# A change to a kernel

A Trainium2 kernel in Tile for eight cores. Each change is traced through the code before it is run; then its result is given, and at the end why.

## The inputs

From the reference program:

~~~python
D_MODEL = 4096
BATCH = 1
SEQ = 256
DEPTH = 1
CHUNK = 64
Q_BLOCK = 128
RET_HEADS = 8
RET_HEAD_DIM = 256
RET_WIDTH = RET_HEADS * RET_HEAD_DIM
FOX_HEADS = 16
FOX_HEAD_DIM = 128
FOX_WIDTH = FOX_HEADS * FOX_HEAD_DIM
N_BRANCH = 2
ROPE_BASE = 10000.0
LN_EPS = 1e-5
DEEPNORM_ALPHA = (2.0 * DEPTH) ** 0.25
DEEPNORM_BETA = (8.0 * DEPTH) ** -0.25
COL_SIZES = (RET_WIDTH, RET_WIDTH, RET_WIDTH, RET_WIDTH,
             FOX_WIDTH, FOX_WIDTH, FOX_WIDTH, FOX_WIDTH,
             FOX_HEADS, N_BRANCH * D_MODEL)
IN_COLS = 4 * RET_WIDTH + 4 * FOX_WIDTH + FOX_HEADS + N_BRANCH * D_MODEL
kernel_name = "hybrid_retention_fox_gated_deepnorm"
_first_inputs = setup_float32
_narrow_inputs = setup_float32
~~~

The reference program's inputs, by name, type and shape, before any split over the cores:

~~~text
x: bfloat16 [1, 256, 4096]
ln_in_g: bfloat16 [4096]
ln_in_b: bfloat16 [4096]
w_in: bfloat16 [1, 4096, 24592]
b_gate: bfloat16 [1, 8192]
b_forget: bfloat16 [1, 16]
ret_norm_g: bfloat16 [1, 2048]
ret_norm_b: bfloat16 [1, 2048]
w_branch_ret: bfloat16 [1, 2048, 4096]
w_branch_fox: bfloat16 [1, 2048, 4096]
w_out: bfloat16 [1, 4096, 4096]
ln_post_g: bfloat16 [1, 4096]
ln_post_b: bfloat16 [1, 4096]
~~~

## The kernel

This version passes the check below.

~~~python
import math
import numpy as np
import ml_dtypes
import concourse.bass as bass
from concourse import mybir
F32 = mybir.dt.float32
BF16 = mybir.dt.bfloat16
ALU = mybir.AluOpType
ACTF = mybir.ActivationFunctionType
AX = mybir.AxisListType
S = 256
D = 4096
EPS = 1e-5
ALPHA = 2.0 ** 0.25
GROUP = [list(range(8))]
WARM = 9
def input_shard_spec():
    eight = ("core_a", "core_b", "hbm")
    return {
        "ret_norm_g": (None, eight),
        "ret_norm_b": (None, eight),
        "w_branch_ret": (None, None, eight),
        "w_branch_fox": (None, None, eight),
        "w_out": (None, None, eight),
        "ln_post_g": (None, eight),
        "ln_post_b": (None, eight),
    }
def _tables():
    half = 128
    inv = (10000.0 ** (-np.arange(half, dtype=np.float32) / half)).astype(np.float32)
    ang = inv[:, None] * np.arange(S, dtype=np.float32)[None, :]
    rope = np.stack([np.cos(ang), np.sin(ang)], axis=1).astype(np.float32)
    h = np.arange(8, dtype=np.float64)
    lg = np.log1p(-(2.0 ** (-5.0 - h)))
    l = np.arange(S)[:, None]
    j = np.arange(S)[None, :]
    ok = (l // 64) <= (j // 64)
    dec = np.exp(lg[:, None, None] * np.abs(l - j)[None]) * ok[None] / 16.0
    dec = dec.reshape(8, 2, 128, S).transpose(0, 2, 1, 3).reshape(8, 128, 2 * S).astype(np.float32)
    p = np.arange(128)
    causal = np.where(p[None, :] <= p[:, None], 0.0, -1e30).astype(ml_dtypes.bfloat16)
    causal = np.concatenate([causal, np.eye(128, dtype=ml_dtypes.bfloat16)], axis=1)
    return rope, dec, causal
def kernel(tc, ins, outs):
    nc = tc.nc
    out = outs[0]
    rope_np, dec_np, causal_np = _tables()
    rope_d = nc.inline_tensor(rope_np, name="rope_tab")
    dec_d = nc.inline_tensor(dec_np, name="dec_tab")
    causal_d = nc.inline_tensor(causal_np, name="causal_tab")
    pid_sp = nc.sync.partition_id()
    pid_pool = nc.gpsimd.partition_id()
    x = ins["x"][:, :, :].rearrange("b s d -> (b s) d")
    w_in = ins["w_in"][:, :, :].rearrange("l k c -> (l k) c")
    w_in_v = w_in.rearrange("(j p k) c -> j p k c", j=4, p=128, k=8)
    from contextlib import ExitStack
    with ExitStack() as ctx:
        const = ctx.enter_context(tc.tile_pool(name="const", bufs=1))
        wpool = ctx.enter_context(tc.tile_pool(name="wpool", bufs=16))
        tmp = ctx.enter_context(tc.tile_pool(name="tmp", bufs=2))
        xsh = ctx.enter_context(tc.tile_pool(name="xsh", bufs=4))
        big = ctx.enter_context(tc.tile_pool(name="big", bufs=4))
        acc = ctx.enter_context(tc.tile_pool(name="acc", bufs=6, space=bass.MemoryType.PSUM))
        aux = ctx.enter_context(tc.tile_pool(name="aux", bufs=2, space=bass.MemoryType.PSUM))
        E = mybir.EngineType
        ctx.enter_context(tc.manual_schedule(engines={E.PE, E.DVE, E.Activation, E.SP}))
        pool_order = ExitStack()
        pool_order.enter_context(tc.manual_schedule(engines={E.Pool}))
        xin = [xsh.tile([128, 8, 256], BF16, name="xsh", tag="xsh") for j in range(4)]
        gcol_b = [const.tile([128, 4, 8], BF16, name=f"gcol_b{a}") for a in range(2)]
        def load_x(j, engs):
            for g in range(4):
                c0 = j * 1024 + g * 256
                src = x[:, c0:c0 + 256].rearrange("(tb i) c -> i tb c", i=32)
                engs[g % len(engs)].dma_start(out=xin[j][32 * g:32 * g + 32], in_=src)
                if j == 0 and g == 2:
                    nc.scalar.dma_start(out=gcol_b[0][:, 0], in_=gsrc[0][:, 0])
        def load_w(off, j, mul=256, cuts=(0, 8)):
            t = wpool.tile([128, 8, 256], BF16, name="wt", tag="wt")
            for a, b in zip(cuts, cuts[1:]):
                nc.sync.dma_start(out=t[:, a:b], in_=w_in_v[j, :, a:b, bass.ds(pid_sp * mul + off, 256)])
            return t
        QR, KR, VR, GR, QF, KF, VF, GF = [i * 2048 for i in range(8)]
        FL = 16384
        GT = 16400
        zero = tmp.tile([128, 512], BF16, name="zero", tag="cen")
        nc.vector.memset(zero[:], 0.0)
        ones = const.tile([128, 1], F32, name="ones")
        epsc = const.tile([128, 1], F32, name="epsc")
        nc.vector.memset(epsc[:], EPS)
        dummy = const.tile([128, 1], F32, name="dummy")
        gsrc = [ins[nm][:].rearrange("(j p k) -> p j k", j=4, p=128, k=8) for nm in ("ln_in_g", "ln_in_b")]
        wt0 = {}
        for j in range(4):
            load_x(j, [nc.sync, nc.scalar, nc.scalar, nc.gpsimd] if j == 0 else [nc.sync])
            if j == 0:
                nc.gpsimd.dma_start(out=gcol_b[1][:, 0], in_=gsrc[1][:, 0])
                nc.gpsimd.memset(ones[:], 1.0)
            if j == 1:
                for a in range(2):
                    nc.sync.dma_start(out=gcol_b[a][:, 1:4], in_=gsrc[a][:, 1:4])
            for b, off in ([(4, QF)] if j == 0 else []) + list(enumerate((QR, KR, VR, GR))):
                wt0[b, j] = load_w(off, j, cuts=(0, 2, 5, 8) if b == 4 else (0, 4, 8) if j == 0 and b < 2 else (0, 2, 8) if b == 0 else (0, 8))
        wq = {}
        for nm, off in (("qf", QF), ("kf", KF), ("vf", VF), ("gf", GF)):
            wq[nm] = [None] * 4
        dma = nc.sync.dma_start
        cb = const.tile([128, 256], BF16, name="cb")
        wq["qf"][0] = wt0[4, 0]
        rope = const.tile([128, 2, 256], F32, name="rope")
        dma(out=rope[:], in_=rope_d[:, :, :])
        wq["qf"][1] = load_w(QF, 1)
        dma(out=cb[:], in_=causal_d[:, :])
        causal, ident = cb[:, 0:128], cb[:, 128:256]
        wq["qf"][2] = load_w(QF, 2)
        wq["qf"][3] = load_w(QF, 3)
        dec = const.tile([128, 2, 256], F32, name="dec")
        rn_b = const.tile([128, 2, 2], BF16, name="rn_b")
        wf = const.tile([128, 4, 16], BF16, name="wf")
        dma(out=wf[:], in_=w_in_v[:, :, bass.ds(pid_sp, 1), FL:FL + 16].rearrange("j p o c -> p j (o c)"))
        for j in range(4):
            wq["kf"][j] = load_w(KF, j)
        dma(out=dec[:].rearrange("p a b -> p (a b)"), in_=dec_d[bass.ds(pid_sp, 1), :, :].rearrange("o p c -> (o p) c"))
        for a, nm in enumerate(("ret_norm_g", "ret_norm_b")):
            dma(out=rn_b[:, a], in_=ins[nm][:, :].rearrange("l (h p) -> p (l h)", p=128))
        bf_b = const.tile([16, 1], BF16, name="bf_b")
        dma(out=bf_b[:], in_=ins["b_forget"][:, :].rearrange("l h -> h l"))
        bg_b = const.tile([128, 2, 4], BF16, name="bg_b")
        for j in range(4):
            wq["vf"][j] = load_w(VF, j)
        for a in range(2):
            dma(out=bg_b[:, a], in_=ins["b_gate"][0, bass.ds(pid_sp * 512 + a * 4096, 512)].rearrange("(c p) -> p c", p=128))
        xown = const.tile([128, 4, 256], BF16, name="xown")
        lnin_b2 = const.tile([128, 2, 256], BF16, name="lnin_b2")
        lnp_b2 = const.tile([128, 2, 256], BF16, name="lnp_b2")
        for h in range(2):
            ph = slice(64 * h, 64 * h + 64)
            dma(out=xown[ph], in_=x[:, bass.ds(pid_sp * 512 + h * 256, 256)].rearrange("(u t) c -> t u c", u=4))
            for a in range(2):
                dma(out=lnin_b2[ph, a, :], in_=ins[("ln_in_g", "ln_in_b")[a]][bass.ds(pid_sp * 512 + h * 256, 256)].unsqueeze(0).to_broadcast([64, 256]))
                dma(out=lnp_b2[ph, a, :], in_=ins[("ln_post_g", "ln_post_b")[a]][0:1, h * 256:h * 256 + 256].to_broadcast([64, 256]))
        for j in range(4):
            wq["gf"][j] = load_w(GF, j)
        wg = {}
        for br in range(2):
            for blk in range(2):
                wg[br, blk] = [load_w(GT + br * 4096 + blk * 256, j, mul=512) for j in range(4)]
        wbr = []
        for nm in ("w_branch_ret", "w_branch_fox"):
            v = ins[nm][:, :, :].rearrange("l (q k p) c -> (l q) p k c", q=4, k=4, p=128)
            lst = []
            for q in range(4):
                t = wpool.tile([128, 4, 512], BF16, name="wt", tag="wt")
                dma(out=t[:], in_=v[q])
                lst.append(t)
            wbr.append(lst)
        wo = []
        last_loads = []
        v = ins["w_out"][:, :, :].rearrange("l (q k p) c -> (l q) p k c", q=8, k=4, p=128)
        for q in range(8):
            t = wpool.tile([128, 4, 512], BF16, name="wt", tag="wt")
            for k in ((slice(0, 2), slice(2, 4)) if q < 3 else (slice(0, 4),)):
                last_loads.append(dma(out=t[:, k], in_=v[q, :, k]))
            wo.append(t)
        yr_all = big.tile([128, 8, 512], BF16, name="big", tag="big")
        yf_all = big.tile([128, 8, 512], BF16, name="big", tag="big")
        m_all = [big.tile([128, 8, 512], BF16, name="big", tag="big") for hf in range(2)]
        bs_all = [const.tile([128, 2, 8, 9], F32, name=f"bs_all{u}") for u in range(4)]
        cc = ctx.enter_context(tc.collective(replica_groups=GROUP, shared_outs=[yr_all[:], yf_all[:], m_all[0][:], m_all[1][:], *[b[:] for b in bs_all]], sems=16))
        def gather(i, dst, src):
            inc = cc.remote_dma_broadcast_einops(dst, src, remote_sem=cc.sems[i], repeat="R p f -> S p R f")
            cc.wait_inc(cc.sems[i], inc, acquire=[dst])
        warm = aux.tile([128, 512], F32, name="warm", tag="aux")
        for i in range(WARM):
            nc.tensor.matmul(warm[:], lhsT=zero[:, 0:128], rhs=zero[:], start=True, stop=True)
        nc.tensor.matmul(warm[:, 0:256], lhsT=zero[:, 0:128], rhs=zero[:, 0:256], start=True, stop=True)
        nc.scalar.activation(out=dummy[:], in_=epsc[:], func=ACTF.Sqrt)
        gcol = const.tile([128, 32], F32, name="gcol")
        xg = [const.tile([128, 8, 258], BF16, name=f"xg{j}") for j in range(4)]
        st = const.tile([128, 2, 4, 8], F32, name="st")
        nc.gpsimd.tensor_copy(gcol[:, 0:8], gcol_b[0][:, 0])
        for a in (0, 1):
            nc.gpsimd.tensor_copy(xg[0][:, :, 256 + a], gcol_b[a][:, 0, :])
        def prepare(j):
            x32 = xin[j][:].bitcast(F32)
            plan = ("ap", "ap", "ap", "vv") if j == 0 else ("ap", "va", "pa", "pa")
            xts = {}
            def turn(k2):
                xts[k2] = tmp.tile([128, 256], F32, name="xt", tag="xt", bufs=4)
                nc.vector.transpose(out=xts[k2][:].rearrange("p (a b) -> p a b", b=32), in_=x32[:, :, k2:128:4])
            for k2 in range(4):
                if k2 not in xts:
                    turn(k2)
                if k2 == 0:
                    for kt in ((1, 2, 3) if j == 0 else (1,)):
                        turn(kt)
                if j == 1 and k2 == 0:
                    nc.gpsimd.tensor_copy(gcol[:, 8:32], gcol_b[0][:, 1:4].rearrange("p j k -> p (j k)"))
                if j > 0 and k2 == 0:
                    for a in range(2):
                        nc.gpsimd.tensor_copy(xg[j][:, :, 256 + a], gcol_b[a][:, j, :])
                xtb = xts[k2][:].bitcast(BF16).rearrange("p (t two) -> p t two", two=2)
                for par in range(2):
                    kk = k2 * 2 + par
                    g = gcol[:, j * 8 + kk:j * 8 + kk + 1]
                    o = xg[j][:, kk, 0:256]
                    who = plan[k2][par]
                    if who == "a":
                        nc.scalar.activation(out=o, in_=xtb[:, :, par], func=ACTF.Identity, scale=g)
                    else:
                        (nc.vector if who == "v" else nc.gpsimd).tensor_scalar(out=o, in0=xtb[:, :, par], scalar1=g, scalar2=0.0, op0=ALU.mult, op1=ALU.add)
            nc.vector.tensor_reduce(out=st[:, 0, j, :], in_=xin[j][:], axis=AX.X, op=ALU.add)
            for tb in range(8):
                junk = tmp.tile([128, 256], BF16, name="junk", tag="junk")
                nc.scalar.activation(out=junk[:], in_=xin[j][:, tb, :], func=ACTF.Square, accum_out=st[:, 1, j, tb:tb + 1])
        def mm_block(tiles_j, halves=2, hooks={}, j0=0):
            res = []
            for hf in range(halves):
                ps = acc.tile([128, 258], F32, name="ps", tag="acc")
                res.append(ps)
            for j in range(j0, 4):
                for kk in range(8):
                    for hf in range(halves):
                        nc.tensor.matmul(res[hf][:], lhsT=tiles_j[j][:, kk, hf * 128:hf * 128 + 128], rhs=xg[j][:, kk, :], start=(j == j0 and kk == 0), stop=(j == 3 and kk == 7))
                if j in hooks:
                    hooks[j]()
            return res
        st2 = const.tile([128, 16], F32, name="st2")
        ps0 = [acc.tile([128, 258], F32, name="ps", tag="acc") for _ in range(6)]
        raw_qf = const.tile([128, 2, 258], F32, name="raw_qf")
        raw = []
        for j in range(4):
            prepare(j)
            if j == 3:
                nc.vector.tensor_reduce(out=st2[:].rearrange("p (a t) -> p a t", a=2), in_=st[:].rearrange("p a j t -> p a t j"), axis=AX.X, op=ALU.add)
            if j == 0:
                first = [aux.tile([128, 258], F32, name="ps", tag="aux") for _ in range(2)]
                for kk in range(8):
                    for hf in range(2):
                        nc.tensor.matmul(first[hf][:], lhsT=wt0[4, 0][:, kk, hf * 128:hf * 128 + 128], rhs=xg[0][:, kk, :], start=(kk == 0), stop=(kk == 7))
                for hf in range(2):
                    nc.scalar.copy(raw_qf[:, hf, :], first[hf][:])
                ps0 += [aux.tile([128, 258], F32, name="ps", tag="aux") for _ in range(2)]
            for b in range(4):
                for kk in range(8):
                    for hf in range(2):
                        nc.tensor.matmul(ps0[b * 2 + hf][:], lhsT=wt0[b, j][:, kk, hf * 128:hf * 128 + 128], rhs=xg[j][:, kk, :], start=(j == 0 and kk == 0), stop=(j == 3 and kk == 7))
                if j == 3 and b < 3:
                    raw.append(xsh.tile([128, 2, 258], F32, name="xsh", tag="xsh"))
                    for hf in range(2):
                        nc.scalar.copy(raw[b][:, hf, :], ps0[2 * b + hf][:])
        pool_order.close()
        ms = const.tile([128, 2, 8], F32, name="ms")
        sq = const.tile([128, 8], F32, name="sq")
        bc = const.tile([128, 2, 256], F32, name="bc")
        def broadcast(a):
            nc.vector.transpose(out=bc[:, a, :], in_=ms[:, a, :].unsqueeze(2).to_broadcast([128, 8, 32]))
        for w in (64, 32):
            other = const.tile([128, 16], F32, name=f"other{w}")
            for a in range(0, 128, w):
                b = a ^ w
                nc.vector.tensor_copy(other[a:a + w], st2[b:b + w])
            nc.vector.tensor_tensor(out=st2[:], in0=st2[:], in1=other[:], op=ALU.add)
        nc.vector.tensor_scalar(out=ms[:, 0, :], in0=st2[:, 0:8], scalar1=-1.0 / 4096.0, scalar2=None, op0=ALU.mult)
        nc.vector.tensor_tensor(out=sq[:], in0=ms[:, 0, :], in1=ms[:, 0, :], op=ALU.mult)
        nc.vector.scalar_tensor_tensor(out=sq[:], in0=st2[:, 8:16], scalar=1.0 / 4096.0, in1=sq[:], op0=ALU.mult, op1=ALU.subtract)
        nc.vector.tensor_scalar(out=sq[:], in0=sq[:], scalar1=0.0, scalar2=None, op0=ALU.max)
        nc.scalar.activation(out=sq[:], in_=sq[:], func=ACTF.Sqrt, bias=epsc[:])
        broadcast(0)
        nc.vector.reciprocal(out=ms[:, 1, :], in_=sq[:])
        broadcast(1)
        NMU = bc[:, 0, :]
        RS = bc[:, 1, :]
        def then(late, early, why):
            tc.add_manual_dep(late.ins, early.ins.name, mybir.DependencyInfo(mybir.DependencyClass.Sync, mybir.DependencyReason.DATA), reason=why)
        hhl = const.tile([128, 2, 64], BF16, name="hhl")
        def residual(after):
            col = const.tile([128, 4, 2], F32, name="col")
            for g in range(4):
                pg = slice(32 * g, 32 * g + 32)
                nc.gpsimd.tensor_copy(col[pg], ms[pg].rearrange("p a (u v) -> p u a v", v=2)[:, :, :, g % 2])
            for u in range(4):
                o = hres[:, u, :]
                first = nc.gpsimd.tensor_scalar(out=o, in0=xown[:, u, :], scalar1=col[:, u, 0:1], scalar2=col[:, u, 1:2], op0=ALU.add, op1=ALU.mult)
                then(first, after, "the vector and Pool engines' turns come first")
                nc.gpsimd.tensor_tensor(out=o, in0=o, in1=lnin_b2[:, 0, :], op=ALU.mult)
                nc.gpsimd.tensor_tensor(out=o, in0=o, in1=lnin_b2[:, 1, :], op=ALU.add)
                nc.gpsimd.tensor_scalar(out=o, in0=o, scalar1=2.0 * ALPHA, scalar2=0.0, op0=ALU.mult, op1=ALU.add)
            nc.gpsimd.tensor_copy(hhl[:, 0], hres[:, 3, 192:256])
            nc.gpsimd.tensor_tensor(out=hhl[:, 1], in0=hres[:, 3, 192:256], in1=hhl[:, 0], op=ALU.subtract)
        def unfold(pss, np_=128, more=None):
            gbs, ts, out_ = [], [], []
            for i, ps in enumerate(pss):
                gb = tmp.tile([128, 2], F32, name="gb", tag="gb", bufs=6)
                if more is None:
                    nc.vector.tensor_copy(gb[:np_], ps[:np_, 256:258])
                else:
                    nc.vector.tensor_tensor(out=gb[:np_], in0=ps[:np_, 256:258], in1=more[:np_, i, 256:258], op=ALU.add)
                gbs.append(gb)
            for ps, gb in zip(pss, gbs):
                t = tmp.tile([128, 256], F32, name="t", tag="unf", bufs=3)
                nc.vector.scalar_tensor_tensor(out=t[:np_], in0=NMU[:np_], scalar=gb[:np_, 0:1], in1=ps[:np_, 0:256], op0=ALU.mult, op1=ALU.add)
                ts.append(t)
            if more is not None:
                for i, t in enumerate(ts):
                    nc.vector.tensor_tensor(out=t[:np_], in0=t[:np_], in1=more[:np_, i, 0:256], op=ALU.add)
            for t, gb in zip(ts, gbs):
                t2 = tmp.tile([128, 256], F32, name="t2", tag="unf2", bufs=3)
                nc.vector.tensor_tensor(out=t2[:np_], in0=t[:np_], in1=RS[:np_], op=ALU.mult)
                out_.append((t2, gb))
            return out_
        def biased(pss, names, dt=BF16, pool=const, more=None):
            res = []
            for (t2, gb), name in zip(unfold(pss, more=more), names):
                o = pool.tile([128, 256], dt, name=name, tag=name)
                nc.scalar.activation(out=o[:], in_=t2[:], func=ACTF.Identity, bias=gb[:, 1:2])
                res.append(o)
            return res
        def silu2(pss, names):
            un = unfold(pss)
            res, parts = [], []
            hbs = []
            for t2, gb in un:
                hb = tmp.tile([128, 1], F32, name="hb", tag="hb")
                nc.vector.tensor_scalar(out=hb[:], in0=gb[:, 1:2], scalar1=0.5, scalar2=None, op0=ALU.mult)
                hbs.append(hb)
            for (t2, gb), hb in zip(un, hbs):
                gg = tmp.tile([128, 256], F32, name="gg", tag="gg")
                nc.scalar.activation(out=gg[:], in_=t2[:], func=ACTF.Identity, bias=gb[:, 1:2])
                th = tmp.tile([128, 256], F32, name="th", tag="th")
                nc.scalar.activation(out=th[:], in_=t2[:], func=ACTF.Tanh, bias=hb[:], scale=0.5)
                parts.append((th, gg))
            def finish():
                for (th, gg), name in zip(parts, names):
                    o = const.tile([128, 256], BF16, name=name)
                    nc.vector.scalar_tensor_tensor(out=o[:], in0=th[:], scalar=1.0, in1=gg[:], op0=ALU.add, op1=ALU.mult)
                    res.append(o)
                return res
            return finish
        def rotate(ab, name):
            a, b = ab
            o = const.tile([128, 2, 256], BF16, name=name)
            C, Sn = rope[:, 0, :], rope[:, 1, :]
            uv = []
            for p, q in ((C, Sn), (Sn, C)):
                u = tmp.tile([128, 256], F32, name="u", tag="rotu")
                v = tmp.tile([128, 256], F32, name="v", tag="rotv")
                nc.gpsimd.tensor_tensor(out=v[:], in0=b[:], in1=q, op=ALU.mult)
                nc.vector.tensor_tensor(out=u[:], in0=a[:], in1=p, op=ALU.mult)
                uv.append((u, v))
            def finish():
                for half, op in enumerate((ALU.subtract, ALU.add)):
                    nc.vector.tensor_tensor(out=o[:, half, :], in0=uv[half][0][:], in1=uv[half][1][:], op=op)
                return o
            return finish
        def turned(src, o, lower=False, movers=(nc.gpsimd.tensor_copy,) * 4):
            t = tmp.tile([128, 2, 2, 4, 32], BF16, name="turn", tag="xt", bufs=4)
            if lower:
                nc.vector.memset(t[:, 0, 1], 0.0)
            for a in range(2):
                n = 1 if lower and a == 0 else 2
                nc.vector.transpose(out=t[:, a, 0:n].rearrange("p b q i -> p (b q) i"), in_=src[a][:, 0:128 * n].rearrange("p (k i) -> p k i", i=32))
            to = o.rearrange("p b (a r i) -> p r a b i", a=2, r=4)
            for r in range(4):
                for q in range(4):
                    movers[r](to[32 * q:32 * q + 32, r], t[32 * r:32 * r + 32, :, :, q, :])
        xs = tmp.tile([128, 4, 258], BF16, name="xs", tag="ya")
        for j in range(4):
            nc.gpsimd.tensor_copy(xs[:, j, :], xg[j][:, bass.ds(pid_pool, 1), :].rearrange("p o n -> p (o n)"))
        psf4 = acc.tile([128, 258], F32, name="psf4", tag="acc")
        def forget_parts():
            for j in range(4):
                nc.tensor.matmul(psf4[32 * j:32 * j + 16, :], lhsT=wf[:, j, :], rhs=xs[:, j, :], start=True, stop=True)
        psq = mm_block(wq["qf"], hooks={1: forget_parts}, j0=1)
        vrT = biased([raw[2][:, 0, :], raw[2][:, 1, :]], ("vrT0", "vrT1"))
        gfin = silu2(ps0[6:8], ("sgr0", "sgr1"))
        qab = biased([raw[0][:, 0, :], raw[0][:, 1, :]], ("rota", "rotb"), F32, tmp)
        kab = biased([raw[1][:, 0, :], raw[1][:, 1, :]], ("rota", "rotb"), F32, tmp)
        qfin = rotate(qab, "qT")
        qT = qfin()
        kfin = rotate(kab, "kT")
        kT = kfin()
        sgr = gfin()
        v_r = const.tile([128, 2, 256], BF16, name="v_r")
        psk = mm_block(wq["kf"])
        fpart = tmp.tile([16, 4, 258], F32, name="fpart", tag="cen")
        for q in range(4):
            nc.scalar.activation(out=fpart[:, q, :], in_=psf4[32 * q:32 * q + 16, :], func=ACTF.Copy)
        fs = const.tile([16, 258], F32, name="fs")
        for q in range(2):
            nc.gpsimd.tensor_tensor(out=fpart[:, 2 * q, :], in0=fpart[:, 2 * q, :], in1=fpart[:, 2 * q + 1, :], op=ALU.add)
        nc.gpsimd.tensor_tensor(out=fs[:], in0=fpart[:, 0, :], in1=fpart[:, 2, :], op=ALU.add)
        qfT = biased(psq, ("qfT0", "qfT1"), more=raw_qf)
        ((ft, fgb),) = unfold([fs], 16)
        fz = const.tile([16, 256], F32, name="fz")
        nc.vector.tensor_scalar(out=fz[:], in0=ft[0:16, :], scalar1=fgb[0:16, 1:2], scalar2=None, op0=ALU.add)
        fr = m_all[0][0:16]
        fr = fr.rearrange("p r f -> p (r f)").bitcast(F32).rearrange("p (r f) -> p r f", r=8)
        gather(15, fr, fz[:])
        for n in (4, 2, 1):
            nc.gpsimd.tensor_tensor(out=fr[:, 0:n, :], in0=fr[:, 0:n, :], in1=fr[:, n:2 * n, :], op=ALU.add)
        turned([v[:] for v in vrT], v_r[:])
        sT = const.tile([128, 2, 256], BF16, name="sT")
        for lb in range(2):
            j0 = lb * 128
            pss = acc.tile([128, 256], F32, name="pss", tag="acc")
            for dh in range(2):
                nc.tensor.matmul(pss[:, j0:256], lhsT=kT[:, dh, lb * 128:lb * 128 + 128], rhs=qT[:, dh, j0:256], start=(dh == 0), stop=(dh == 1))
            nc.vector.tensor_tensor(out=sT[:, lb, j0:256], in0=pss[:, j0:256], in1=dec[:, lb, j0:256], op=ALU.mult)
        psv = mm_block(wq["vf"])
        kfT = biased(psk, ("kfT0", "kfT1"))
        rn = const.tile([128, 2, 2], F32, name="rn")
        nc.vector.tensor_scalar(out=rn[:], in0=rn_b[:], scalar1=0.5, scalar2=None, op0=ALU.mult)
        pso = []
        for jb in range(2):
            ps = aux.tile([128, 256], F32, name="pso", tag="aux")
            for lb in range(jb + 1):
                nc.tensor.matmul(ps[:], lhsT=sT[:, lb, jb * 128:jb * 128 + 128], rhs=v_r[:, lb, :], start=(lb == 0), stop=(lb == jb))
            pso.append(ps)
        psgf = mm_block(wq["gf"])
        z = tmp.tile([16, 256], F32, name="z", tag="rotu")
        nc.vector.tensor_scalar(out=z[:], in0=fr[:, 0, :], scalar1=bf_b[:], scalar2=None, op0=ALU.add)
        za = tmp.tile([16, 256], F32, name="za", tag="rotv")
        nc.scalar.activation(out=za[:], in_=z[:], func=ACTF.Abs)
        nc.scalar.activation(out=za[:], in_=za[:], func=ACTF.Exp, scale=-1.0)
        nc.vector.tensor_scalar(out=za[:], in0=za[:], scalar1=1.0, scalar2=None, op0=ALU.add)
        nc.scalar.activation(out=za[:], in_=za[:], func=ACTF.Ln)
        yn = const.tile([128, 2, 256], BF16, name="yn")
        mv = tmp.tile([128, 2, 2], F32, name="mv", tag="mv")
        rv = tmp.tile([128, 2], F32, name="rv", tag="rv")
        bsr = [tmp.tile([128, 6], F32, name="bs", tag="bs") for _ in range(2)]
        for jb in range(2):
            nc.vector.bn_stats(out=bsr[jb][:], in_=pso[jb][:])
        for jb in range(2):
            nc.vector.bn_aggr(out=mv[:, jb, :], in_=bsr[jb][:])
        nc.scalar.activation(out=rv[:], in_=mv[:, :, 1], func=ACTF.Sqrt, bias=epsc[:])
        nc.vector.scalar_tensor_tensor(out=z[:], in0=z[:], scalar=0.0, in1=za[:], op0=ALU.min, op1=ALU.subtract)
        cum = tmp.tile([16, 256], F32, name="cum", tag="rota")
        one2 = tmp.tile([16, 256], F32, name="one2", tag="rotb")
        nc.gpsimd.memset(one2[:], 1.0)
        nc.vector.tensor_tensor_scan(out=cum[:], data0=one2[:], data1=z[:], initial=0.0, op0=ALU.mult, op1=ALU.add)
        vfT = biased(psv, ("vfT0", "vfT1"))
        nc.vector.reciprocal(out=rv[:], in_=rv[:])
        for jb in range(2):
            nc.vector.tensor_scalar(out=yn[:, jb, :], in0=pso[jb][:], scalar1=mv[:, jb, 0:1], scalar2=rv[:, jb:jb + 1], op0=ALU.subtract, op1=ALU.mult)
        ncum = tmp.tile([32, 256], F32, name="ncum", tag="rotu")
        nc.gpsimd.memset(ncum[:], 0.0)
        nc.vector.tensor_scalar(out=ncum[0:16], in0=cum[:], scalar1=-math.sqrt(128.0), scalar2=None, op0=ALU.mult)
        ncumT = tmp.tile([32, 8, 32], F32, name="ncumT", tag="rotv")
        nc.vector.transpose(out=ncumT[:].rearrange("p b h -> p (b h)"), in_=ncum[:])
        own = const.tile([128, 2, 8], F32, name="own")
        for g in range(4):
            nc.gpsimd.tensor_copy(own[32 * g:32 * g + 32], ncumT[:, :, bass.ds(pid_pool * 2, 2)].rearrange("p b h -> p h b"))
        yr = const.tile([128, 2, 256], BF16, name="yr")
        ynT = tmp.tile([128, 2, 256], BF16, name="ynT", tag="xt", bufs=4)
        turned([yn[:, jb, :] for jb in range(2)], ynT[:])
        v_f = const.tile([128, 2, 256], BF16, name="v_f")
        turned([v[:] for v in vfT], v_f[:])
        sc = 128.0 ** -0.5
        yf = const.tile([128, 2, 256], BF16, name="yf")
        pT = [const.tile([128, 2, 256], BF16, name=f"pT{h}") for h in range(2)]
        bg = const.tile([128, 2, 4], F32, name="bg")
        nc.vector.tensor_copy(bg[:], bg_b[:])
        bias = xsh.tile([128, 2, 3, 128], F32, name="xsh", tag="xsh")
        def logits_bias():
            for h in range(2):
                nc.vector.transpose(out=bias[:, h, 1:3, :].rearrange("p b k -> p (b k)"), in_=own[:, h, :].unsqueeze(2).to_broadcast([128, 8, 32]))
            for b in (0, 2):
                nc.vector.tensor_tensor(out=bias[:, :, b, :], in0=bias[:, :, max(b, 1), :], in1=causal.unsqueeze(1).to_broadcast([128, 2, 128]), op=ALU.add)
        gate = {}
        gtile = {}
        def logits_mm(h, pool, tag):
            Ls = []
            for qb in range(2):
                n = (qb + 1) * 128
                L = pool.tile([128, 256], F32, name="L", tag=tag)
                nc.tensor.matmul(L[:, 0:n], lhsT=qfT[h][:, qb * 128:qb * 128 + 128], rhs=kfT[h][:, 0:n], start=True, stop=True)
                Ls.append(L)
            return Ls
        def softmax(h, Ls):
            mx = [tmp.tile([128, 1], F32, name="mx", tag="mx") for _ in range(2)]
            sm = [tmp.tile([128, 1], F32, name="sm", tag="sm") for _ in range(2)]
            rs = [tmp.tile([128, 1], F32, name="rs", tag="rs") for _ in range(2)]
            pe = [tmp.tile([128, 256], F32, name="pe", tag="xt", bufs=4) for _ in range(2)]
            pb = [tmp.tile([128, 256], BF16, name="pb", tag="pb") for _ in range(2)]
            for qb in range(2):
                n = (qb + 1) * 128
                nc.vector.tensor_tensor_reduce(out=pe[qb][:, 0:n], in0=Ls[qb][:, 0:n], in1=bias[:, h, qb:2 * qb + 1, :].rearrange("p b k -> p (b k)"), scale=1.0, scalar=-3e38, op0=ALU.add, op1=ALU.max, accum_out=mx[qb][:])
            for qb in range(2):
                nc.vector.tensor_scalar(out=mx[qb][:], in0=mx[qb][:], scalar1=-sc, scalar2=None, op0=ALU.mult)
            for qb in range(2):
                n = (qb + 1) * 128
                nc.scalar.activation(out=pe[qb][:, 0:n], in_=pe[qb][:, 0:n], func=ACTF.Exp, bias=mx[qb][:], scale=sc, accum_out=sm[qb][:])
            for qb in range(2):
                nc.vector.reciprocal(out=rs[qb][:], in_=sm[qb][:])
            for qb in range(2):
                n = (qb + 1) * 128
                nc.vector.tensor_scalar(out=pb[qb][:, 0:n], in0=pe[qb][:, 0:n], scalar1=rs[qb][:], scalar2=0.5, op0=ALU.mult, op1=ALU.mult)
            return pb
        def weigh(h):
            pso = aux.tile([128, 256], F32, name="pso2", tag="aux")
            for qb in range(2):
                for kb in range(qb + 1):
                    nc.tensor.matmul(pso[:, qb * 128:qb * 128 + 128], lhsT=v_f[:, kb, h * 128:h * 128 + 128], rhs=pT[h][:, kb, qb * 128:qb * 128 + 128], start=(kb == 0), stop=(kb == qb), skip_group_check=True)
            nc.vector.tensor_tensor(out=yf[:, h, :], in0=pso[:], in1=sgf[h][:], op=ALU.mult)
        def gate_evac(br, blk, psx):
            if br not in gtile:
                gtile[br] = xsh.tile([128, 4, 256], F32, name="xsh", tag="xsh")
            un = unfold(psx)
            hbs = []
            for i in range(2):
                hb = tmp.tile([128, 1], F32, name="hb", tag="hb")
                nc.vector.tensor_scalar(out=hb[:], in0=un[i][1][:, 1:2], scalar1=bg[:, br, blk * 2 + i:blk * 2 + i + 1], scalar2=0.5, op0=ALU.add, op1=ALU.mult)
                hbs.append(hb)
            for i in range(2):
                c = blk * 2 + i
                gate[br, c] = gtile[br][:, c, :]
                last = nc.scalar.activation(out=gate[br, c], in_=un[i][0][:], func=ACTF.Tanh, bias=hbs[i][:], scale=0.5)
            return last
        ps00 = mm_block(wg[0, 0])
        logits_bias()
        sgf = silu2(psgf, ("sgf0", "sgf1"))()
        hres = xsh.tile([128, 4, 256], F32, name="xsh", tag="xsh")
        L0 = logits_mm(0, acc, "acc")
        gate_evac(0, 0, ps00)
        for eh in range(2):
            ya = tmp.tile([128, 256], F32, name="ya", tag="ya")
            nc.vector.tensor_scalar(out=ya[:], in0=ynT[:, eh, :], scalar1=rn[:, 0, eh:eh + 1], scalar2=rn[:, 1, eh:eh + 1], op0=ALU.mult, op1=ALU.add)
            nc.vector.tensor_tensor(out=yr[:, eh, :], in0=ya[:], in1=sgr[eh][:], op=ALU.mult)
        gather(0, yr_all[:], yr[:].rearrange("p a t -> p (a t)"))
        L1 = logits_mm(1, aux, "aux")
        ps01 = mm_block(wg[0, 1])
        turned([p[:] for p in softmax(0, L0)], pT[0][:], lower=True)
        turned([p[:] for p in softmax(1, L1)], pT[1][:], lower=True, movers=(nc.vector.tensor_copy, nc.vector.tensor_copy, nc.scalar.copy, nc.scalar.copy))
        ps10 = mm_block(wg[1, 0], hooks={1: lambda: (weigh(0), weigh(1))})
        gather(1, yf_all[:], yf[:].rearrange("p a t -> p (a t)"))
        last = gate_evac(0, 1, ps01)
        then(last_loads[2], last, "exchange ahead of the weights")
        residual(last)
        gate_evac(1, 0, ps10)
        ps11 = mm_block(wg[1, 1])
        ysrc = (yr_all, yf_all)
        for hf in range(2):
            mine = const.tile([128, 4, 128], BF16, name=f"mine{hf}")
            def branch(br, c):
                ps = acc.tile([128, 128], F32, name="pbr", tag="acc")
                for kt in range(16):
                    R, a = kt // 2, kt % 2
                    nc.tensor.matmul(ps[:], lhsT=wbr[br][kt // 4][:, kt % 4, c * 128:c * 128 + 128], rhs=ysrc[br][:, R, a * 256 + hf * 128:a * 256 + hf * 128 + 128], start=(kt == 0), stop=(kt == 15))
                return ps
            order = [(0, 0), (0, 1), (0, 2), (0, 3), (1, 0), (1, 1), (1, 2), (1, 3)] if hf == 0 else [(br, c) for c in range(4) for br in range(2)]
            held = {}
            for br, c in order:
                held[br, c] = branch(br, c)
                if hf == 0 and (br, c) == (0, 0):
                    gate_evac(1, 1, ps11)
                if br == 0:
                    continue
                ma = tmp.tile([128, 128], F32, name="ma", tag="ma")
                mb = tmp.tile([128, 128], F32, name="mb", tag="mb")
                nc.vector.scalar_tensor_tensor(out=ma[:], in0=gate[0, c][:, hf * 128:hf * 128 + 128], scalar=1.0, in1=held[0, c][:], op0=ALU.add, op1=ALU.mult)
                nc.vector.scalar_tensor_tensor(out=mb[:], in0=gate[1, c][:, hf * 128:hf * 128 + 128], scalar=1.0, in1=held[1, c][:], op0=ALU.add, op1=ALU.mult)
                made = nc.vector.tensor_tensor(out=mine[:, c, :], in0=ma[:], in1=mb[:], op=ALU.add)
            gather(2 + hf, m_all[hf][:], mine[:].rearrange("p a t -> p (a t)"))
            if hf == 0:
                for load in last_loads[-2:]:
                    then(load, made, "exchange ahead of the last weights")
        land = [t[:].rearrange("p r f -> p (r f)")[:, 2048 * i:2048 * i + 2048].rearrange("p (r f) -> p r f", r=8) for t in (yr_all, yf_all) for i in range(2)]
        nc.scalar.activation(out=dummy[:], in_=epsc[:], func=ACTF.Ln)
        eps4 = const.tile([128, 1], F32, name="eps4")
        nc.vector.memset(eps4[:], 4.0 * EPS)
        rr = xsh.tile([128, 4, 256], F32, name="xsh", tag="xsh")
        def share_stats(u, bs):
            sem = cc.sems[4 + u]
            inc = cc.remote_dma_broadcast_einops(bs_all[u][:, 0], bs[:], remote_sem=sem, repeat="R p f -> S p R f")
            for h in range(2):
                inc += cc.remote_dma_broadcast_einops(bs_all[u][64 - 64 * h:128 - 64 * h, 1], bs[64 * h:64 * h + 64], remote_sem=sem, repeat="R p f -> S p R f")
            cc.wait_inc(sem, inc, acquire=[bs_all[u][:]])
        with tc.manual_schedule(engines={E.Pool}):
            for u in range(4):
                r = rr[:, u, :]
                bs = const.tile([128, 9], F32, name=f"bsl{u}")
                b0 = const.tile([128, 6], F32, name=f"bs0{u}")
                nc.vector.memset(bs[:, 0:1], 192.0)
                for i, sl in enumerate((slice(0, 192), slice(192, 256))):
                    ps = acc.tile([128, sl.stop - sl.start], F32, name="po", tag="acc")
                    last = u == 3 and i == 1
                    for s in range(2 if last else 0):
                        for h in range(2):
                            nc.tensor.matmul(ps[64 * h:64 * h + 64, :], lhsT=ident[:, 64 * h:64 * h + 64], rhs=hhl[:, s], start=(s == 0), stop=False)
                    for kt in range(32):
                        R, c = kt // 4, kt % 4
                        k0 = c * 128 + 64 * (u % 2)
                        for h in range(2):
                            nc.tensor.matmul(ps[64 * h:64 * h + 64, :], lhsT=m_all[u // 2][:, R, k0:k0 + 64], rhs=wo[R][:, c, h * 256 + sl.start:h * 256 + sl.stop], start=(kt == 0 and not last), stop=(kt == 31))
                    if not last:
                        nc.vector.tensor_tensor(out=r[:, sl], in0=ps[:], in1=hres[:, u, sl], op=ALU.add)
                    if i == 0:
                        nc.vector.bn_stats(out=b0[:], in_=r[:, sl])
                        nc.vector.bn_aggr(out=bs[:, 1:3], in_=b0[:])
                    else:
                        nc.scalar.activation(out=bs[:, 2:3], in_=bs[:, 2:3], func=ACTF.Copy, scale=192.0)
                        nc.vector.bn_stats(out=bs[:, 3:9], in_=ps[:] if last else r[:, sl])
                    if last:
                        nc.vector.tensor_copy(r[:, sl], ps[:])
                share_stats(u, bs)
                mv = const.tile([128, 2], F32, name=f"mvp{u}")
                nc.vector.bn_aggr(out=mv[:], in_=bs_all[u][:].rearrange("p a r c -> p (a r c)"))
                sd = const.tile([128, 1], F32, name=f"sd{u}")
                nc.scalar.activation(out=sd[:], in_=mv[:, 1:2], func=ACTF.Ln, bias=eps4[:])
                nc.scalar.activation(out=sd[:], in_=sd[:], func=ACTF.Exp, scale=-0.5)
                cen = tmp.tile([128, 256], F32, name="cen", tag="cen")
                ob = const.tile([128, 256], BF16, name=f"ob{u}")
                nc.vector.scalar_tensor_tensor(out=cen[:], in0=r, scalar=mv[:, 0:1], in1=lnp_b2[:, 0, :], op0=ALU.subtract, op1=ALU.mult)
                nc.vector.scalar_tensor_tensor(out=ob[:], in0=cen[:], scalar=sd[:], in1=lnp_b2[:, 1, :], op0=ALU.mult, op1=ALU.add)
                n = (1, 2, 2, 2)[u]
                m = 128 // n
                for q in range(n):
                    gather((8, 9, 11, 13)[u] + q, land[u][m * q:m * q + m], ob[m * q:m * q + m])
                m = min(m, 64)
                with tc.If(pid_sp == 0):
                    for q in range(128 // m):
                        h, t0 = m * q // 64, 64 * u + m * q % 64
                        nc.sync.dma_start(out=out[0, t0:t0 + m, :].rearrange("t (r c) -> t r c", c=512)[:, :, 256 * h:256 * h + 256], in_=land[u][m * q:m * q + m])
~~~

## The check

Each version is built for the chip and then run in the instruction-level simulator with its race detector on. The run must end, and the outputs must be finite and agree with the reference within bounds. A version can fail by a data race, a semaphore race, a deadlock, NaN or inf, wrong values, a read of memory that it has not written, or a refusal by the build. The simulator fills memory that was never written with NaN and refuses most reads of bytes that still belong to an earlier tile. Tile gives a tile its slot at its first write; tiles of one tag take their slots in the order in which the code first writes them, while other ready work may be reordered; a deadlock over slots is found when the kernel is built. The race detector takes semaphore waits and drains, with what follows from them, as order. Queue order serves between TensorE's matmuls and transposes, except in the row-tile case below; on another engine it does not order a compute instruction's write after an earlier compute instruction's read, whatever the distance. It also counts as data races, when nothing orders them, two engines on one PSUM bank and 32-partition quadrant, reads included; two matmuls from different row tiles of one tiling mode into one bank and quadrant; and two Pool instructions in which different Q7 cores both read or both write the same 16 partitions, the cores being counted from each operand's start partition. A wait on an engine's compute instruction covers its earlier compute instructions. Most reads of SBUF or PSUM bytes last written under another tensor's name are refused, padding included.

## Change 1, to the kernel above

~~~diff
--- before.py
+++ after.py
@@ -566,9 +566,6 @@
                 for load in last_loads[-2:]:
                     then(load, made, "exchange ahead of the last weights")
         land = [t[:].rearrange("p r f -> p (r f)")[:, 2048 * i:2048 * i + 2048].rearrange("p (r f) -> p r f", r=8) for t in (yr_all, yf_all) for i in range(2)]
-        nc.scalar.activation(out=dummy[:], in_=epsc[:], func=ACTF.Ln)
-        eps4 = const.tile([128, 1], F32, name="eps4")
-        nc.vector.memset(eps4[:], 4.0 * EPS)
         rr = xsh.tile([128, 4, 256], F32, name="xsh", tag="xsh")
         def share_stats(u, bs):
             sem = cc.sems[4 + u]
@@ -607,8 +604,7 @@
                 mv = const.tile([128, 2], F32, name=f"mvp{u}")
                 nc.vector.bn_aggr(out=mv[:], in_=bs_all[u][:].rearrange("p a r c -> p (a r c)"))
                 sd = const.tile([128, 1], F32, name=f"sd{u}")
-                nc.scalar.activation(out=sd[:], in_=mv[:, 1:2], func=ACTF.Ln, bias=eps4[:])
-                nc.scalar.activation(out=sd[:], in_=sd[:], func=ACTF.Exp, scale=-0.5)
+                nc.gpsimd.tensor_scalar(out=sd[:], in0=mv[:, 1:2], scalar1=4.0 * EPS, scalar2=-0.5, op0=ALU.add, op1=ALU.pow)
                 cen = tmp.tile([128, 256], F32, name="cen", tag="cen")
                 ob = const.tile([128, 256], BF16, name=f"ob{u}")
                 nc.vector.scalar_tensor_tensor(out=cen[:], in0=r, scalar=mv[:, 0:1], in1=lnp_b2[:, 0, :], op0=ALU.subtract, op1=ALU.mult)
~~~

### Trace

1. Hunks in order.
   - Hunk 1 removes the `Ln` activation into `dummy`, the `eps4` tile (4 bytes per partition, pool const) and its VectorE memset.
   - Hunk 2 removes two ScalarE activations, `Ln` with `bias=eps4` and then `Exp` with `scale=-0.5`. It adds one `nc.gpsimd.tensor_scalar` from `mv[:, 1:2]` to `sd[:]`, both [128,1] F32 in SBUF, with immediates 4e-5 and -0.5 and ops add, pow. It runs four times, u = 0..3.
   - No PSUM bank or collective semaphore changes.

2. Does anything still read the removed names? `eps4` was read only by the removed `Ln`. `dummy` is still written by the earlier `Sqrt` activation and read by nothing. The removed `dummy` write only warmed a table; the Trainium skill says the load is placed before every activation that needs one, so correctness does not need it. The remaining ScalarE call in the loop is `func=ACTF.Copy, scale=192.0`, which needs neither `Ln` nor `Exp`. No wait is left without its increment, since the removed instructions carried no hand-written semaphore.

3. Is the formula the same? Before: exp(-0.5 · ln(var + 4·1e-5)). After: (var + 4e-5)^-0.5. These are equal. Operand order: op0 with scalar1 gives the sum, and op1 with scalar2 raises that sum to -0.5; -0.5 is the exponent, not the base. `hres` carries `2.0 * ALPHA`, so the fourfold epsilon is kept. The variance comes from `bn_aggr`, so the base is a non-negative number plus 4e-5. Pow therefore has a positive base: neither NaN nor inf.

4. Is the operand legal for Pool? The Trainium skill (PSUM) says GpSimd cannot access PSUM. `mv` and `sd` come from `const`, a default SBUF pool, so that closes. Both are F32, start at partition 0, and are 4-byte aligned (`mv[:, 1:2]` is 4 bytes in). The two-immediate form on Pool already appears in `scalar1=2.0 * ALPHA, scalar2=0.0`. Whether pow is accepted on this engine is not shown by the printed lines, and the Trainium skill does not say. It remains a residual risk of refusal, not a finding.

5. Who writes the bytes first? `nc.vector.bn_aggr(out=mv[:]...)` writes both columns of `mvp{u}` before the read. `sd{u}` gets its first write from the new instruction over all 128 partitions, then the VectorE line for `ob` reads it as `scalar=sd[:]`. Names are distinct for each u, so no slot is reused. The edges DVE to Pool and Pool to DVE are ordinary tile dependencies, which Tile turns into semaphore waits.

6. Can the new Pool instruction close a cycle? It lies inside `tc.manual_schedule(engines={E.Pool})`, so Pool order follows the code.
   - u = 0: if the broadcasts of `share_stats` sit on Pool, they precede pow, and the landing gather on sems[8] follows it. Pow waits for `mv`, hence for all eight cores' statistics. Each core issues its statistics before its own pow, so none waits for another's pow.
   - The gather already waited for `ob`, which already needed `mv`; the new block sits only slightly earlier in the same chain.
   - u = 1: its statistics need `hres[:, 1]` and matmuls, neither of which needs a Pool instruction after pow(0) beyond its own `share_stats`. DVE reaches u = 1 only after `ob0`, which needs pow(0), which needs only the earlier `bn_aggr`.
   - u = 3 repeats it with sems[7], then 13 and 14. No cycle.

7. Does the residual work on Pool get caught? It is traced earlier, and `r` for u reads `hres[:, u]`. Pow(0) reads nothing that a later residual instruction supplies: `mv0` already depends on `hres[:, 0]`. Work for u = 1..3 could at most be delayed until pow(0) ends. No loop forms.

8. Q7 rule: do different cores touch the same 16 partitions? Pow starts at partition 0 on both operands and covers 128, so core k takes 16k to 16k+15. `mv` and `sd` are touched by no other Pool compute instruction. The collective sends read `ob` and `bs`, not `sd`. No race on `mv` or `sd`.

9. Does removing ScalarE work lose an order that protected `land`, which overlays `yr_all` and `yf_all`? A remote write to `land` follows `ob`, which follows `cen` and `mv`, which follow `bs_all` from every core. Each core's statistics follow its `po` matmuls, which follow the branch matmuls on the in-order PE. The chain passes through `mv`, not through ScalarE, and stays whole.

10. Weighing: const shrinks, values agree and no order is lost. The riskiest new access is Pool reading `mv` and DVE reading `sd`, closed by `bn_aggr` before and `scalar=sd[:]` after. The open doubt is a refusal of pow on Pool. The forecast is a pass.

Verdict before the run: it passes the check (chance of passing: 77 in 100).

### Result

The version was refused by the build.

~~~text
AssertionError: tensor_scalar on nc.gpsimd: op0=add and op1=pow must each be one of bypass, add, subtract, mult, max, min, is_equal, is_gt, is_ge, is_le, is_lt, the Pool engine's TENSOR_SCALAR op set (neuron-cc: NCC_IXCG966 "Instruction engine check failed (Pool)"; a bit-vector op pair is a Vector-engine-only form there, NCC_IBIR766). not_equal and the bit-vector ops run on nc.vector.tensor_scalar; divide, pow, mod and abs_max on neither engine's tensor_scalar
~~~

## Trying a fix

Steps 4 and 10 left this refusal as an open doubt, not a finding. The message rejects the pair `op0=add`, `op1=pow` of `tensor_scalar` on `nc.gpsimd`. `add` is in the printed Pool set and `pow` is not; it belongs to neither engine's `tensor_scalar`, so a move to `nc.vector` would be refused as well. The line for `sd` added by hunk 2 sets this off; the other printed Pool calls of `tensor_scalar` use only add and mult. The repair tried here supplies (var + 4e-5)^-0.5 without pow, `Ln`, `Exp` or `eps4`. Pool can keep the epsilon addition; VectorE's `reciprocal` and then a `Sqrt` activation give the root. Both calls already occur in the kernel, and the square root of the reciprocal is the required power.

~~~diff
--- before.py
+++ after.py
@@ -605,5 +605,7 @@
                 nc.vector.bn_aggr(out=mv[:], in_=bs_all[u][:].rearrange("p a r c -> p (a r c)"))
                 sd = const.tile([128, 1], F32, name=f"sd{u}")
-                nc.gpsimd.tensor_scalar(out=sd[:], in0=mv[:, 1:2], scalar1=4.0 * EPS, scalar2=-0.5, op0=ALU.add, op1=ALU.pow)
+                nc.gpsimd.tensor_scalar(out=sd[:], in0=mv[:, 1:2], scalar1=4.0 * EPS, scalar2=1.0, op0=ALU.add, op1=ALU.mult)
+                nc.vector.reciprocal(out=sd[:], in_=sd[:])
+                nc.scalar.activation(out=sd[:], in_=sd[:], func=ACTF.Sqrt)
                 cen = tmp.tile([128, 256], F32, name="cen", tag="cen")
                 ob = const.tile([128, 256], BF16, name=f"ob{u}")
~~~

Add and mult are both in the printed Pool set, so the refusal goes. The base is positive, and its reciprocal is finite. Tile orders `mv`, Pool, VectorE, ScalarE and the read for `ob` through `sd`. ScalarE meets `Sqrt` where `Ln` and `Exp` stood, so its order closes no new cycle. No tile is added. The remaining risk is a fault in the Pool order that the refusal hid, since Pool now waits for `mv` before the landing gathers; those already depended on it. Chance of passing: 88 in 100.

The patched version passed the check.

The run confirms that the build accepts the add and mult pair on Pool and that values and order pass; the patched version was not run on a chip. The patch cures the fault. It gives up a part of the change: the root returns to ScalarE as `Sqrt`, and VectorE gains a `reciprocal`, so Pool keeps just the epsilon addition. VectorE could do that addition too; no run tested this.

## Why change 1 failed

The deciding rule comes from the message: each of the two ops of a Pool `tensor_scalar` must lie in that engine's fixed set. It is tested when the instruction is built, so no value, order or semaphore matters. Before the change, `Ln` with `bias=eps4[:]` and then `Exp` with `scale=-0.5` gave the inverse root on ScalarE, so no power op was asked of Pool.

On a chip. The build refuses this version, so no program exists and nothing reaches a chip.

The trace in hindsight. Step 4 met the deciding question and left it open: "Whether pow is accepted on this engine is not shown by the printed lines". It supported the instruction by the form `scalar1=2.0 * ALPHA, scalar2=0.0`, but that line uses `op0=ALU.mult, op1=ALU.add`. It shows that two immediates are accepted on Pool and says nothing of `pow`. Step 10 repeated the doubt, yet the verdict gave 77 for a pass.

The printed code gave a hint. Every Pool `tensor_scalar` and `tensor_tensor` in the passing kernel uses only add, subtract and mult, and `pow` appears nowhere. The kernel reaches an inverse root by other means in three places: `Sqrt` followed by `nc.vector.reciprocal` for `sq` and for `rv`, and `Ln` then `Exp` for `sd`. That is no proof, but an op that no printed line uses deserved more weight. The patched version uses the two calls of the first of these means in the other order, `reciprocal` and then `Sqrt`.

To carry over. When a change moves arithmetic to a `tensor_scalar` on Pool or VectorE, check each of `op0` and `op1` against that engine's op set; a passing line with the same operand form but other ops does not show that the new op is accepted.
